# A change to a kernel

A Trainium2 kernel in Tile. Each change is traced through the code before it is run; then its result is given, and at the end why.

## The inputs

From the reference program:

~~~python
D_MODEL = 1024
BATCH = 1
SEQ = 512
DEPTH = 1
GRID_W = 64
CTX_LEN = 256
DN_HEADS = 8
DN_HEAD_DIM = 128
DN_WIDTH = DN_HEADS * DN_HEAD_DIM
SHORT_CONV = 5
CHUNK = 64
POOL_GROUPS = 4
POOL_WINDOWS = (2, 4, 8, 16)
POOL_WIDTH = D_MODEL
POOL_GROUP_DIM = POOL_WIDTH // POOL_GROUPS
D_MIX = DN_WIDTH + POOL_WIDTH
PROJ_SIZES = (3 * DN_WIDTH, 4 * DN_HEADS, DN_WIDTH, POOL_WIDTH, POOL_WIDTH)
D_PROJ = sum(PROJ_SIZES)
PROJ_SPLITS = tuple(int(s) for s in np.cumsum(PROJ_SIZES)[:-1])
EPS = 1e-6
DEPTH_2 = 2
N_HEADS = 8
HEAD_DIM = 64
ATTN_WIDTH = N_HEADS * HEAD_DIM
CONV_CH = 512
CONV_K = 31
D_FF = 2816
D_PLE = 256
Q_BLOCK = 128
FFN_RES = 0.5
Q0 = 0
K0 = Q0 + ATTN_WIDTH
V0 = K0 + ATTN_WIDTH
F0 = V0 + ATTN_WIDTH
C0 = F0 + N_HEADS
GA0 = C0 + 2 * CONV_CH
GC0 = GA0 + D_MODEL
IN_COLS = GC0 + D_MODEL
_drawn_inputs = setup_inputs
def setup_inputs(seed=0):
    out = dict(first_inputs(seed))
    for name, value in second_inputs(seed + 1).items():
        if name != "x":
            out[name + "_2"] = value
    return out
def setup_inputs(seed=0):
    import zlib
    import numpy as np
    out = dict(_drawn_inputs(seed))
    spreads = {}
    factors = {'ctx': 3.077, 'c_ctx': 3.66, 'b_mod': 4.848, 'conv_b_2': 3.861, 'g_ple_2': 5.145}
    for name, (base, spread) in spreads.items():
        noise = np.random.default_rng([zlib.crc32(name.encode()), seed]).standard_normal(out[name].shape)
        drawn = base * np.exp(spread * noise) if base else spread * noise
        out[name] = __import__('jax').numpy.asarray(drawn.astype(out[name].dtype))
    for name, factor in factors.items():
        out[name] = (out[name] * factor).astype(out[name].dtype)
    return out
~~~

## The kernel

This version passes the check below. Parts that the changes do not touch are left out, as marked.

~~~python
import numpy as np
from contextlib import ExitStack
import concourse.bass as bass
import concourse.tile as tile
from concourse import mybir
F32 = mybir.dt.float32
F32R = mybir.dt.float32r
AF = mybir.ActivationFunctionType
ALU = mybir.AluOpType
PSUM = bass.MemoryType.PSUM
P = 128
S = 512
D = 1024
KD = D // P
FF = 2816
NFF = FF // P
HALF = NFF // 2
GRP = 8
UNIT = 4
AHEAD = 3
ENG2 = dict(pe="v", dup="a", pt="vv")
BANKS2 = (4, 4)
TAPS0 = 12
TAPSV = 8
GATES0 = 1
FILL = (3, 4, 3, 0, 1, 2, 1, 2)
TAPS1 = (1, 1, 2, 1)
TAPS2 = 12
CONV_AT = 5
NEG = -float(2 ** 100)
EPS = 1e-6
# ... lines 32 to 34 left out
        def ffn(a, b):
            for half in range(2):
                for j in range(half * HALF, half * HALF + HALF):
                    for base in (0, FF):
                        o.extend((a, l, k * P, base + j * P) for k in range(KD))
                for m in range(KD):
                    o.extend((b, l, j * P, m * P) for j in range(half * HALF, half * HALF + HALF))
# ... lines 42 to 66 left out
def pack(order, arrays):
    ng = -(-len(order) // GRP)
    out = np.zeros((ng, P, GRP, P), np.float32)
    for i, (name, l, r, c) in enumerate(order):
        out[i // GRP, :, i % GRP, :] = arrays[name][l, r:r + P, c:c + P]
    return out.reshape(ng, P, GRP * P)
class Stream:
    def __init__(self, tc, pool, dram, order, whole=()):
        self.tc, self.nc, self.pool, self.dram, self.order, self.whole = tc, tc.nc, pool, dram, order, whole
        self.i = 0
        self.units = {}
        self.raw = {}
    def _load(self, u):
# ... lines 80 to 83 left out
        if g not in self.raw:
            self.raw = {g: self.pool.tile([P, GRP * P], F32, tag="wraw", name="wraw", bufs=3)}
# ... lines 86 to 91 left out
        hi = self.pool.tile([P, UNIT * P], F32R, tag="whi", name="whi", bufs=3)
        lo = self.pool.tile([P, UNIT * P], F32R, tag="wlo", name="wlo", bufs=3)
# ... lines 94 to 97 left out
    def get(self, key, n=1):
        assert self.order[self.i] == key, (self.i, self.order[self.i], key)
        u = self.i // UNIT
        assert (self.i + n - 1) // UNIT == u
        self._load(u)
        self._load(u + 1)
        self.units.pop(u - 1, None)
        hi, lo = self.units[u]
        o = (self.i % UNIT) * P
        self.i += n
        return hi[:, o:o + n * P], None if lo is None else lo[:, o:o + n * P]
    def group(self, dst):
        assert self.i % GRP == 0
        self.nc.sync.dma_start(dst, self.dram[self.i // GRP])
        self.i += GRP
class K:
    pass
def make_consts(tc, kk, cpool):
    nc = tc.nc
    kk.ident = cpool.tile([P, P], F32, name="ident")
    nc.gpsimd.memset(kk.ident, 0.0)
    nc.gpsimd.affine_select(out=kk.ident, in_=kk.ident, compare_op=ALU.not_equal, fill=1.0, base=0,
                            pattern=[[-1, P]], channel_multiplier=1)
    kk.ones = {}
    for n in (1024, 512):
        t = cpool.tile([P, P], F32, name=f"ones{n}")
        nc.vector.memset(t, 1.0 / n)
        kk.ones[n] = t
    kk.epsb = cpool.tile([P, 1], F32, name="epsb")
    nc.vector.memset(kk.epsb, EPS)
    kk.identr = cpool.tile([P, P], F32R, name="identr")
    nc.vector.tensor_copy(kk.identr, kk.ident)
def mm3(nc, ps, w, x, start, stop):
    wh, wl = w
    xh, xl = x
    nc.tensor.matmul(ps, lhsT=wh, rhs=xh, start=start, stop=False)
    nc.tensor.matmul(ps, lhsT=wh, rhs=xl, start=False, stop=False)
    nc.tensor.matmul(ps, lhsT=wl, rhs=xh, start=False, stop=stop)
def split_scaled(nc, hi, lo, src, scale):
    nc.scalar.activation(hi, src, AF.Copy, scale=scale)
    nc.vector.scalar_tensor_tensor(lo, src, scale, hi.bitcast(F32), op0=ALU.mult, op1=ALU.subtract)
def split(nc, hi, lo, src):
    nc.scalar.copy(hi, src)
    nc.vector.tensor_tensor(lo, src, hi.bitcast(F32), op=ALU.subtract)
def par_col(par, po, name, l, m, j=0):
    o = po[name][0] + (l * po[name][1] + m) * po[name][2] + j
    return par[:, o:o + 1]
def block2(tc, kk, W, h, xp, x0, sq0, p_t, par, out_t):
    nc = tc.nc
    with ExitStack() as ctx:
        cp = ctx.enter_context(tc.tile_pool(name="b2c", bufs=1))
        mp = ctx.enter_context(tc.tile_pool(name="b2m", bufs=1))
        gp = ctx.enter_context(tc.tile_pool(name="b2g", bufs=1))
        tp = ctx.enter_context(tc.tile_pool(name="b2t", bufs=1))
        sp = ctx.enter_context(tc.tile_pool(name="b2s", bufs=1))
        acc = ctx.enter_context(tc.tile_pool(name="b2a", bufs=BANKS2[0], space=PSUM))
        aux = ctx.enter_context(tc.tile_pool(name="b2u", bufs=BANKS2[1], space=PSUM))
        NB = 6
        CV = ("gh8", "gl8", "gh9", "gl9", "gh10", "gl10", "cy0", "cy1")
        po = kk.paroff
        def pcol(name, l, m, j=0):
            return par_col(par, po, name, l, m, j)
        def tmp(name="t", shape=(P, S), dt=F32):
            return tp.tile(list(shape), dt, tag="t", name=name, bufs=NB)
        def psum(name):
            return acc.tile([P, S], F32, tag="acc", name=name)
        def paux(name, shape=(P, S)):
            return aux.tile(list(shape), F32, tag="aux", name=name)
        qk2 = [[[cp.tile([66, S], F32R, name=f"{n}2{b}{i}") for n in "qk"] for i in range(2)] for b in range(2)]
# ... lines 167 to 171 left out
        maskr = cp.tile([P, P], F32R, name="maskr")
        mt = tmp("mt", (P, P))
        nc.gpsimd.memset(mt, 0.0)
        nc.gpsimd.affine_select(out=mt, in_=mt, compare_op=ALU.is_ge, fill=NEG, base=0,
                                pattern=[[-1, P]], channel_multiplier=1)
# ... lines 177 to 180 left out
        def mtile(i, name, dt=F32R):
            return mp.tile([P, S], dt, tag=f"m{i}", name=name)
        def prep(m, gname, l, alt=False):
            if alt:
                nx[0][m], nx[1][m] = mtile(2 * m, f"nh{m}"), mtile(2 * m + 1, f"nl{m}")
            else:
                nx[0][m] = xp.tile([P, S], F32R, tag=f"xh{m}", name=f"xh{m}")
                nx[1][m] = xp.tile([P, S], F32R, tag=f"xl{m}", name=f"xl{m}")
            split_scaled(nc, nx[0][m], nx[1][m], h[m], pcol(gname, l, m))
            sumsq(m)
            if m == KD - 1:
                xh[:], xl[:] = nx[0], nx[1]
        def sumsq(m):
            if m == 0:
                st.sq = tmp("sq")
                nc.scalar.activation(st.sq, h[m], AF.Square)
            else:
                t = tmp("sqm")
                nc.scalar.activation(t, h[m], AF.Square)
                nc.vector.tensor_tensor(st.sq, st.sq, t, op=ALU.add)
        def rstd(dst, ps, rows=P):
            s = tmp("rs")[:, :dst.shape[-1]]
            nc.scalar.activation(s, ps, AF.Sqrt, bias=kk.epsb)
            nc.vector.reciprocal(dst, s)
            nc.vector.scalar_tensor_tensor(s, dst, -0.5, dst, op0=ALU.mult, op1=ALU.mult)
            nc.vector.scalar_tensor_tensor(s, ps, EPS, s, op0=ALU.add, op1=ALU.mult)
            nc.vector.scalar_tensor_tensor(dst, s, 1.5, dst, op0=ALU.add, op1=ALU.mult)
        def norm(sq=None, n=1024):
            sq = st.sq if sq is None else sq
            ps = paux("ssps")
            nc.tensor.matmul(ps, lhsT=kk.ones[n], rhs=sq, start=True, stop=True)
            R = cp.tile([P, S], F32, tag="R", name="R", bufs=2)
            rstd(R, ps)
            return R
        def proj(name, l, col, ps=None, k_n=KD, x=None):
            ps = psum("pj") if ps is None else ps
            x = (xh, xl) if x is None else x
            for k in range(k_n):
                w = W.get((name, l, k * P, col))
                mm3(nc, ps, w, (x[0][k], x[1][k]), k == 0, k == k_n - 1)
            return ps
        def proj_steps(ps, name, l, col):
            for k in range(KD):
                mm3(nc, ps, W.get((name, l, k * P, col)), (xh[k], xl[k]), k == 0, k == KD - 1)
                yield
        def token_sums(sq):
            ps = paux("ts", (P, 8))
            for t in range(4):
                nc.tensor.matmul(ps[:, 2 * t:2 * t + 2], lhsT=sq[:, t * P:t * P + P], rhs=kk.ones[1024][:, 0:2],
                                 start=True, stop=True)
            return ps[:, ::2]
        def token_rstd(r, v):
            s = sp.tile([P, 4], F32, tag="ts", name="ts", bufs=2)
            nc.scalar.activation(s, v, AF.Sqrt)
            nc.vector.reciprocal(r, s)
            nc.vector.scalar_tensor_tensor(s, r, -0.5, r, op0=ALU.mult, op1=ALU.mult)
            nc.vector.tensor_tensor(s, v, s, op=ALU.mult)
            nc.vector.scalar_tensor_tensor(r, s, 1.5, r, op0=ALU.add, op1=ALU.mult)
        def spread(r):
            ps = paux("spread")
            for t in range(4):
                nc.tensor.matmul(ps[:, t * P:t * P + P], lhsT=r[:, t:t + 1].to_broadcast([P, P]), rhs=kk.ident,
                                 start=True, stop=True)
            return ps
        def first_norm():
            v = [sp.tile([P, 4], F32, name=f"fv{i}") for i in range(2)]
            r = [sp.tile([P, 4], F32, name=f"fr{i}") for i in range(2)]
# ... lines 248 to 255 left out
            R = cp.tile([P, S], F32, tag="R", name="R", bufs=2)
            nc.scalar.copy(R, spread(r[1]))
            def scale_h():
                Rh = tmp("Rh")
                nc.scalar.copy(Rh, spread(r[0]))
                for m in range(KD):
                    nc.vector.tensor_tensor(h[m], h[m], Rh, op=ALU.mult)
            return R, scale_h
        def ffn(l, wi, wo, after, first=False):
            if first:
                R, scale_h = first_norm()
            else:
                R = norm()
            for half in range(2):
                gh, gl = [], []
                for jj in range(HALF):
# ... lines 272 to 280 left out
                    g1 = gp.tile([P, S], F32R, tag=f"gh{jj}", name=f"gh{jj}")
                    g2 = gp.tile([P, S], F32R, tag=f"gl{jj}", name=f"gl{jj}")
# ... lines 283 to 295 left out
        def gt(i, hl, name):
            return gp.tile([P, S], F32R, tag=f"g{hl}{i}", name=name)
        def mixer(l, after):
            R = norm()
# ... lines 300 to 324 left out
            def dup(dst, src):
                if ENG2["dup"] == "a":
                    nc.scalar.copy(dst, src)
                elif ENG2["dup"] == "p":
                    nc.gpsimd.tensor_copy(dst, src)
                else:
                    nc.vector.tensor_copy(dst, src)
            def glu(cb):
                pa = proj("w_in_2", l, 1544 + cb * P)
                pb = proj("w_in_2", l, 1544 + 512 + cb * P)
                a = gp.tile([P, S], F32, tag=CV[cb], name="ca")
                nc.vector.tensor_tensor(a, pa, R, op=ALU.mult)
                b = tmp("cg")
                nc.vector.tensor_tensor(b, pb, R, op=ALU.mult)
                nc.scalar.activation(b, b, AF.Sigmoid)
                nc.vector.tensor_tensor(a, a, b, op=ALU.mult)
                ca.append(a)
            def conv_steps():
                for cb in range(4):
                    yy = gp.tile([P, S], F32, tag=CV[4 + cb], name="cy")
                    nc.vector.tensor_scalar(yy, ca[cb], pcol("conv_w", l, cb, 30), pcol("conv_b", l, cb),
                                            op0=ALU.mult, op1=ALU.add)
                    yield
                    for j in range(29, -1, -1):
                        s = 30 - j
                        nc.vector.scalar_tensor_tensor(yy[:, s:], ca[cb][:, :S - s], pcol("conv_w", l, cb, j),
                                                       yy[:, s:], op0=ALU.mult, op1=ALU.add)
                        yield
                    y.append(yy)
            conv = conv_steps()
            done = [0]
            def taps(n):
                while n > 0 and done[0] < 31 * len(ca):
                    next(conv)
                    done[0] += 1
                    n -= 1
                if done[0] == 124:
                    next(conv, None)
            def heads(hp, qk1, filler):
                rr = [slice(64 * i, 64 * i + 64) for i in range(2)]
                def fill(n):
                    for _ in range(n):
                        next(filler, None)
                pp = [[], []]
                for qb in range(4):
# ... lines 370 to 378 left out
                    for i, ps in enumerate(pss):
                        o = ps[:, :n]
                        nc.tensor.matmul(ps[:, qs], lhsT=kk.identr, rhs=maskr, start=False, stop=True)
                        sm = sp.tile([P, 4], F32, tag="sm", name="sm", bufs=4)
                        nc.vector.tensor_reduce(sm[:, 0:1], o, axis=mybir.AxisListType.X, op=ALU.max, negate=True)
                        pe = cp.tile([P, n], F32, tag=f"pe{qb}", name="pe", bufs=2)
                        nc.scalar.activation(pe, o, AF.Exp, bias=sm[:, 0:1], accum_out=sm[:, 1:2])
                        nc.vector.reciprocal(sm[:, 2:3], sm[:, 1:2])
                        if ENG2["pe"] == "a":
                            nc.scalar.activation(pe, pe, AF.Copy, scale=sm[:, 2:3])
                        else:
                            nc.vector.tensor_scalar(pe, pe, sm[:, 2:3], None, op0=ALU.mult)
# ... lines 391 to 393 left out
                for kb in range(4):
                    n = S - kb * P
                    pts = []
                    for i in range(2):
# ... lines 398 to 404 left out
                        pts.append(t)
                    fill(FILL[4 + kb])
                    for i, r in enumerate(rr):
                        nc.tensor.matmul(po_[r, kb * P:], lhsT=vt[kb][:, hp * P + 64 * i:hp * P + 64 * i + 64], rhs=pts[i],
# ... lines 409 to 417 left out
            Rt = sp.tile([P, 8], F32, tag="Rt", name="Rt")
            rstd(Rt, pst)
            vps = [psum(f"v{t}") for t in range(4)]
            for k in range(KD):
                wh, wl = W.get(("w_in_2", l, k * P, 1024), 4)
                for t in range(4):
                    ts = slice(t * P, t * P + P)
                    nc.tensor.matmul(vps[t], lhsT=xh[k][:, ts], rhs=wh, start=k == 0, stop=False)
                    nc.tensor.matmul(vps[t], lhsT=xl[k][:, ts], rhs=wh, start=False, stop=False)
                    nc.tensor.matmul(vps[t], lhsT=xh[k][:, ts], rhs=wl, start=False, stop=k == KD - 1)
            vt = [mtile(t, f"vt{t}", F32) for t in range(4)]
            for t in range(4):
                nc.scalar.activation(vt[t], vps[t], AF.Copy, scale=Rt[:, 2 * t:2 * t + 1])
            taps(TAPSV)
            pf = proj("f_2", l, 0)
# ... lines 433 to 437 left out
            nc.scalar.activation(e, z, AF.Abs)
            nc.scalar.activation(e, e, AF.Exp, scale=-1.0)
            nc.scalar.activation(e, e, AF.Ln, bias=1.0)
            nc.vector.scalar_tensor_tensor(e, z, 0.0, e, op0=ALU.min, op1=ALU.subtract, reverse1=True)
            c = tmp("c")[0:72]
            nc.vector.tensor_tensor_scan(c, e, e, 0.0, op0=ALU.add, op1=ALU.max)
            cs.append(cp.tile([72, S], F32R, tag="cs", name="cs"))
# ... lines 445 to 447 left out
            def gate_steps(i):
                pg = psum("pj")
                yield from proj_steps(pg, "w_in_2", l, 2568 + i * P)
                g = tmp("ga")
                nc.vector.tensor_tensor(g, pg, R, op=ALU.mult)
                nc.scalar.activation(g, g, AF.Sigmoid)
                gates.append(g)
            def gate(i):
                for _ in gate_steps(i):
                    pass
            def first_gates():
                for i in range(GATES0):
                    yield from gate_steps(i)
# ... lines 461 to 516 left out
        def ple(l, after):
            R = norm()
            pr = [gp.tile([P, S], F32, tag=f"gh{8 + k}", name="pr") for k in range(2)]
# ... lines 520 to 549 left out
        v = sp.tile([P, 4], F32, name="lv")
        r = sp.tile([P, 4], F32, name="lr")
        nc.vector.tensor_scalar(v, token_sums(st.sq), EPS, None, op0=ALU.add)
        token_rstd(r, v)
        R = spread(r)
# ... lines 555 to 559 left out
def blocks(v, n):
    v = np.asarray(v)
    return np.ascontiguousarray(v.reshape(-1, n, P).transpose(2, 0, 1).reshape(P, -1))
def par_block2(a):
    cols, off, at = [], {}, 0
    def add(name, arr, nb, nj):
        nonlocal at
        cols.append(arr)
        off[name] = (at, nb, nj)
        at += arr.shape[1]
# ... lines 570 to 580 left out
def arrays2(a):
    f = np.zeros((2, D, P), np.float32)
    f[:, :, 0:8] = f[:, :, 64:72] = np.asarray(a["w_in_2"])[:, :, 1536:1544]
    r = {k: np.asarray(a[k]) for k in ("w_ff1_in_2", "w_ff1_out_2", "w_in_2", "w_attn_out_2", "w_conv_out_2", "w_out_2",
                           "w_ff2_in_2", "w_ff2_out_2", "w_ple_gate_2", "w_ple_proj_2")}
    r["f_2"] = f
    return r
NX = 512
NCX = 256
NT = NX + NCX
AX = mybir.AxisListType.X
NH = 8
AB_AT = 4
TILED = (1, 1, 0, 0)
LOADS = 'xxxxxxxxccwwwQQKKwwwQQKKww'
PAIRS = [[2 * i, 2 * i + 1, 2 * i + 8, 2 * i + 9] for i in range(4)]
MODACT = 1
STEPS = 'kzmpvcqwf'
BANKS = (3, 2, 3)
ENG = {'uc': 'a', 'ux': 'a', 'kN': 'a', 'vN': 'a', 'B': 'a', 'new': 'a', 'y1': 'a', 'O': 'a', 'y2': 'a', 'S': 'a', 'up': 'a', 'sq': 'v', 'fs': 'v'}
TAIL = ('g4', 'm', 'z', 'c', 'i0', 'd0', 'i1', 'g0', 'o0', 'd1', 'o1', 'f', 'i2', 'd2', 'o2', 'i3', 'd3', 'o3')
POOLS = (2, 4, 8, 16)
def order1():
    o = []
    def rows(name, col, n=KD, r=0):
        o.extend((name, 0, r + k * P, col) for k in range(n))
    def z(hd):
        rows("w_in", 3104 + hd * P)
    def mod(bs):
        for k in range(KD):
            o.extend(("w_mod", 0, k * P, b * P) for b in bs)
# ... lines 612 to 622 left out
    def pool_in(g):
        for e in range(2):
            rows("w_in", 4128 + (2 * g + e) * P)
# ... lines 626 to 644 left out
def arrays1(a):
    ab = np.zeros((1, D, P), np.float32)
    w = np.asarray(a["w_in"])
    ab[:, :, 0:32] = w[:, :, 3072:3104]
    return {"w_mod": np.asarray(a["w_mod"]), "ab": ab, "w_in": w,
            "pool_w": np.asarray(a["pool_w"]).reshape(1, D, 256), "w_out": np.asarray(a["w_out"])}
def par_block1(a):
    cols, off, at = [], {}, 0
    def add(name, arr):
        nonlocal at
        cols.append(np.asarray(arr, np.float32))
        off[name] = at
        at += arr.shape[1]
# ... lines 658 to 668 left out
def pool_counts():
    out = np.zeros((4, 8, 64), np.float32)
    for g, w in enumerate(POOLS):
        def n(m):
            i = np.arange(m)
            return np.clip(i - w // 2 + w, 0, m) - np.clip(i - w // 2, 0, m)
        out[g] = 1.0 / (n(8)[:, None] * n(64)[None, :])
    return out.reshape(4, 512)
def block1(tc, kk, W, h, xp, hp, xt, ctxt, par1, po, rcnt, prep2):
    nc = tc.nc
    with ExitStack() as ctx:
        cp = ctx.enter_context(tc.tile_pool(name="b1c", bufs=1))
        tp = ctx.enter_context(tc.tile_pool(name="b1t", bufs=1))
        sp = ctx.enter_context(tc.tile_pool(name="b1o", bufs=1))
        dp = ctx.enter_context(tc.tile_pool(name="b1d", bufs=2, space=bass.MemoryType.DRAM))
        acc = ctx.enter_context(tc.tile_pool(name="b1a", bufs=BANKS[0], space=PSUM))
        mis = ctx.enter_context(tc.tile_pool(name="b1m", bufs=BANKS[1], space=PSUM))
        chn = ctx.enter_context(tc.tile_pool(name="b1s", bufs=BANKS[2], space=PSUM))
        par = sp.tile([P, par1.shape[1]], F32, name="par1")
        nc.sync.dma_start(par, par1)
        def pcol(name, i=0, n=1):
            return par[:, po[name] + i:po[name] + i + n]
        def tmp(name="t", shape=(P, S), dt=F32):
            return tp.tile(list(shape), dt, tag="t", name=name, bufs=5)
        def scaled(key, dst, src, scale=None):
            if ENG[key] == "v":
                if scale is None:
                    nc.vector.tensor_copy(dst, src)
                else:
                    nc.vector.tensor_scalar(dst, src, scale, None, op0=ALU.mult)
            elif scale is None:
                nc.scalar.copy(dst, src)
            else:
                nc.scalar.activation(dst, src, AF.Copy, scale=scale)
        def pacc(name):
            return acc.tile([P, S], F32, tag="acc", name=name)
        def pchn(name):
            return chn.tile([P, S], F32, tag="chn", name=name)
        def pmis(name):
            return mis.tile([P, S], F32, tag="mis", name=name)
        def triangle(dst, op, fill, pattern, base=0, cm=1, init=0.0):
            nc.gpsimd.memset(dst, init)
            nc.gpsimd.affine_select(out=dst, in_=dst, compare_op=op, fill=fill, base=base,
                                    pattern=pattern, channel_multiplier=cm)
        cons = {}
        for d in range(2):
            t = tmp("tri", (P, P))
            triangle(t, ALU.is_ge, 0.0, [[1, P] if d == 0 else [-1, P]], cm=-1 if d == 0 else 1, init=1.0)
            cons["tri", d] = t
            m = tmp("m", (P, P))
            triangle(m, ALU.is_ge, NEG, [[1, P] if d == 0 else [-1, P]], cm=-1 if d == 0 else 1)
            mr = cp.tile([P, P], F32R, name=f"maskr{d}")
            nc.vector.tensor_copy(mr, m)
            cons["maskr", d] = mr
        for b in (16, 32, 64):
            g = 64 // b
            mk = cp.tile([P, P], F32, name=f"mk{b}")
            mv = mk.rearrange("p (g t b) -> p g t b", t=2, b=b)
            nc.gpsimd.memset(mk, -1.0)
            for t in range(2):
                lo = b if t == 0 else 0
                nc.gpsimd.affine_select(out=mv[:, :, t], in_=mv[:, :, t], compare_op=ALU.is_ge, fill=0.0, base=-lo,
                                        pattern=[[-2 * b, g], [0, b]], channel_multiplier=1)
                nc.gpsimd.affine_select(out=mv[:, :, t], in_=mv[:, :, t], compare_op=ALU.is_ge, fill=0.0, base=lo + b - 1,
                                        pattern=[[2 * b, g], [0, b]], channel_multiplier=-1)
            cons["mk", b] = mk
        onesm = cp.tile([P, P], F32, name="onesm")
        nc.vector.memset(onesm, 1.0)
        zs = sp.tile([80, 16], F32R, name="zsel")
        zt = tmp("zt", (80, 16))
        nc.gpsimd.memset(zt, 0.0)
        for base in (0, -64):
            nc.gpsimd.affine_select(out=zt, in_=zt, compare_op=ALU.not_equal, fill=1.0, base=base,
                                    pattern=[[-1, 16]], channel_multiplier=1)
        nc.vector.tensor_copy(zs, zt)
        DD = []
        for i in range(1):
            lt = cp.tile([112, 16, 16], F32, name=f"Lt{i}")
            nc.gpsimd.memset(lt, 0.0)
            xx = cp.tile([112, 16, 16], F32, name=f"Xx{i}")
            nc.gpsimd.memset(xx, 0.0)
            nc.gpsimd.affine_select(out=xx, in_=xx, compare_op=ALU.not_equal, fill=1.0, base=0,
                                    pattern=[[1, 16], [-1, 16]], channel_multiplier=0)
            DD.append((lt, xx))
        cm = sp.tile([P, 2 * KD + 30], F32, name="cm")
        nc.vector.memset(cm, 0.0)
        for i, nme in enumerate(("c", "cc")):
            nc.scalar.activation(cm[:, i:2 * KD:2], pcol(nme, 0, 8), AF.Silu)
        sum4 = sp.tile([P, 2], F32, name="sum4")
        nc.gpsimd.memset(sum4, 0.0)
        for base in range(0, -P, -32):
            nc.gpsimd.affine_select(out=sum4, in_=sum4, compare_op=ALU.not_equal, fill=1.0, base=base,
                                    pattern=[[-1, 2]], channel_multiplier=1)
        modv = sp.tile([P, 24, 2], F32, name="modv")
        def modulation(bs, tiled, tiles):
            ps = pacc("mod")
            n = P if tiled else 2
            for k in range(KD):
                w = tiles(k)
                if tiled:
                    o = k % 4 * 32
                    nc.tensor.matmul(ps[o:o + 32], lhsT=cm[:, 2 * k:2 * k + 32], rhs=w, start=k < 4, stop=k >= 4)
                else:
                    nc.tensor.matmul(ps[0:2], lhsT=cm[:, 2 * k:2 * k + 2], rhs=w, start=k == 0, stop=k == KD - 1)
            row = tmp("mrow")[0:n]
            with tc.high_priority():
# ... lines 775 to 778 left out
                for j in (0, 2):
                    nc.vector.tensor_tensor(modv[:, bs[j]:bs[j] + 2], pm[:, 2 * j:2 * j + 4].rearrange("p (a b) -> p a b", b=2),
                                            pcol("b_mod", bs[j], 2).unsqueeze(2).to_broadcast([P, 2, 2]), op=ALU.add)
        raw = [[], []]
        mods = []
        for c in LOADS:
            if c == "x":
                m = len(raw[0])
                t = cp.tile([P, NX], F32, tag=f"o{m}", name=f"raw{m}")
                nc.sync.dma_start(t, xt[m * P:m * P + P, :])
                raw[0].append(t)
            elif c == "c":
                m = len(raw[1])
                t = cp.tile([P, 4, NCX], F32, tag="P", name=f"rawc{m}", bufs=2)
                nc.sync.dma_start(t, ctxt[m * P:m * P + 4 * P, :].rearrange("(m p) n -> p m n", p=P))
                raw[1].extend(t[:, j] for j in range(4))
            else:
                if c == "w":
                    t = W.pool.tile([P, 8 * P], F32, tag="wraw", name="mw", bufs=3)
                else:
                    t = cp.tile([P, 12 * P if c == "Q" else 8 * P], F32, tag="QK" if c == "K" else c, name="mw", bufs=2)[:, :8 * P]
                W.group(t)
                mods.append(t)
        def newton(r, v, s):
            nc.vector.scalar_tensor_tensor(s, r, -0.5, r, op0=ALU.mult, op1=ALU.mult)
            nc.vector.tensor_tensor(s, v, s, op=ALU.mult)
            nc.vector.scalar_tensor_tensor(r, s, 1.5, r, op0=ALU.add, op1=ALU.mult)
        def squares(i):
            R, n = raw[i], (NX, NCX)[i]
            sq = sp.tile([P, NT + 6], F32, tag=f"u{n // NX}", name="sq")[:, :n]
            nc.scalar.activation(sq, R[0], AF.Square)
            for m in range(1, KD):
                t = tmp("sqm")[:, :n]
                nc.scalar.activation(t, R[m], AF.Square)
                nc.vector.tensor_tensor(sq, sq, t, op=ALU.add)
            return sq
        def normalize(i, sq):
# ... lines 816 to 826 left out
            for c in range(nt):
                nc.tensor.matmul(pr[:, c * P:c * P + P], lhsT=r[:, c:c + 1].to_broadcast([P, P]), rhs=kk.ident, start=True, stop=True)
            for m in range(KD):
                nc.vector.tensor_tensor(R[m], R[m], pr, op=ALU.mult)
        A = sp.tile([P, KD, 2], F32, name="A")
        xh, xl, ch_, cl_ = [], [], [], []
        def modulated(m):
            nc.vector.tensor_scalar(A[:, m], modv[:, KD + m], 1.0, pcol("gain", m), op0=ALU.add, op1=ALU.mult)
            for i, n in ((1, NCX), (0, NX)):
                t = raw[i][m]
                if MODACT > i:
                    nc.scalar.activation(t, t, AF.Identity, scale=A[:, m, i:i + 1], bias=modv[:, m, i:i + 1])
                else:
                    nc.vector.tensor_scalar(t, t, A[:, m, i:i + 1], modv[:, m, i:i + 1], op0=ALU.mult, op1=ALU.add)
                if i == 0:
                    a = xp.tile([P, S], F32R, tag=f"xh{m}", name=f"xh{m}")
                    b = xp.tile([P, S], F32R, tag=f"xl{m}", name=f"xl{m}")
                    xh.append(a)
                    xl.append(b)
                else:
                    ab_ = hp.tile([P, S], F32R, tag=f"h{m}", name=f"cx{m}")
# ... lines 848 to 851 left out
        def first_modulation(i):
            modulation(PAIRS[i], TILED[i], lambda k: mods[4 * i + k // 2][:, k % 2 * 4 * P:(k % 2 + 1) * 4 * P])
# ... lines 854 to 862 left out
        def project(col, with_ctx, name="w_in"):
            px = pacc("px")
            pc = pacc("pc")[:, :NCX] if with_ctx else None
            for k in range(KD):
                w = W.get((name, 0, k * P, col))
                if with_ctx:
                    mm3(nc, pc, w, (ch_[k], cl_[k]), k == 0, k == KD - 1)
                mm3(nc, px, w, (xh[k], xl[k]), k == 0, k == KD - 1)
            return px, pc
        def chunk(tc_, tx_, c):
            return tc_[:, c * P:c * P + P] if c < 2 else tx_[:, c * P - NCX:c * P - NCX + P]
# ... lines 874 to 881 left out
        def gcol(name):
            return sp.tile([P, 6, 16], F32, name=name)
        z, e, g_ = (tmp(n)[:, :96].rearrange("p (c r) -> p c r", r=16) for n in ("gz", "ge", "gg"))
        beta = gcol("beta")
        ea = sp.tile([P, 16], F32, name="ea")
        nc.scalar.activation(ea, pcol("a_log", 0, 16), AF.Exp)
        nc.vector.tensor_tensor(z, ptv[:, :, 0:16], pcol("dt_bias", 0, 16).unsqueeze(1).to_broadcast([P, 6, 16]), op=ALU.add)
        nc.scalar.activation(beta, ptv[:, :, 16:32], AF.Sigmoid)
        nc.scalar.activation(e, z, AF.Abs)
        nc.scalar.activation(e, e, AF.Exp, scale=-1.0)
        nc.scalar.activation(e, e, AF.Ln, bias=1.0)
        nc.vector.scalar_tensor_tensor(e, z, 0.0, e, op0=ALU.max, op1=ALU.add)
        nc.vector.scalar_tensor_tensor(g_, e, -1.0, ea.unsqueeze(1).to_broadcast([P, 6, 16]), op0=ALU.mult, op1=ALU.mult)
        pg = pmis("G")
        for d in range(2):
            nc.tensor.matmul(pg[:, d * 48:d * 48 + 48], lhsT=cons["tri", d], rhs=g_[:, :, 8 * d:8 * d + 8], start=True, stop=True)
        nc.tensor.matmul(pg[:, 96:192], lhsT=onesm, rhs=g_, start=True, stop=True)
        G, negG, eG, negeG, etail, egl = (gcol(n) for n in ("G", "negG", "eG", "negeG", "etail", "egl"))
        for d in range(2):
            nc.vector.tensor_copy(G[:, :, 8 * d:8 * d + 8], pg[:, d * 48:d * 48 + 48].rearrange("p (c r) -> p c r", r=8))
        gl = pg[:, 96:192].rearrange("p (c r) -> p c r", r=16)
        nc.vector.tensor_scalar(negG, G, -1.0, None, op0=ALU.mult)
        nc.scalar.activation(eG, G, AF.Exp)
        nc.vector.tensor_scalar(negeG, eG, -1.0, None, op0=ALU.mult)
        nc.vector.tensor_tensor(etail, gl, G, op=ALU.subtract)
        nc.scalar.activation(etail, etail, AF.Exp)
        nc.scalar.activation(egl, gl, AF.Exp)
        G2 = tmp("G2")[:, :480].rearrange("p (c r) -> p c r", r=80)
        nc.vector.memset(G2, 0.0)
        Gr = sp.tile([P, 6, 16], F32R, name="Gr")
# ... lines 912 to 914 left out
        GT = cp.tile([80, NT], F32R, name="GT")
# ... lines 916 to 921 left out
        for i in range(4):
            u = sp.tile([P, NT + 6], F32, tag=f"u{i}", name=f"u{i}")
            for o in (0, NCX + 2, NT + 4):
                nc.gpsimd.memset(u[:, o:o + 2], 0.0)
            us[i] = u
        turn = [0]
        def conv5(px, pc, blk, dst):
# ... lines 929 to 938 left out
            t = sp.tile([P, NT + 2], F32, tag="cv", name="cv", bufs=1)[:, :n]
            w = [pcol("conv_w", blk * 5 + j) for j in range(5)]
            nc.scalar.activation(t, u[:, lo:lo + n], AF.Copy, scale=w[2])
            for j in (0, 1, 3, 4):
                nc.vector.scalar_tensor_tensor(t, u[:, lo + j - 2:lo + j - 2 + n], w[j], t, op0=ALU.mult, op1=ALU.add)
# ... lines 944 to 948 left out
        def tok(c):
            o = c * P + (2 if c >= 2 else 0)
            return slice(o, o + P)
        def k_in(hd):
# ... lines 953 to 956 left out
            st.kN = cp.tile([P, 6, P], F32, tag="kN", name="kN", bufs=2)
# ... lines 958 to 962 left out
            ss = sp.tile([P, 4, 6], F32, tag="ssk", name="ssk", bufs=2)
# ... lines 964 to 977 left out
            st.ga = sp.tile([P, 2, 6, 2], F32, tag="ga", name="ga", bufs=2)
            rec = ss[:, 2].unsqueeze(2).to_broadcast([P, 6, 2])
            nc.vector.tensor_tensor(st.ga[:, 0], beta[:, :, hd::8], rec, op=ALU.mult)
            nc.vector.tensor_tensor(st.ga[:, 1], st.ga[:, 0], etail[:, :, hd::8], op=ALU.mult)
            st.rn = ss[:, 1]
            return st
        def v_in(st):
            hd = st.hd
            px, pc = project(2048 + hd * P, True)
            vT = conv5(px, pc, 16 + hd, None)
            st.v = cp.tile([P, 6, P], F32, tag="vN", name="vN", bufs=2)
            for a, b in ((0, 2), (2, 6)):
                pt = pmis("vNp")
                for c in range(a, b):
                    nc.tensor.transpose(pt[:, (c - a) * P:(c - a) * P + P], vT[:, tok(c)], kk.ident)
                for c in range(a, b):
                    scaled("vN", st.v[:, c], pt[:, (c - a) * P:(c - a) * P + P], st.rn[:, c:c + 1])
        def q_in(st):
            hd = st.hd
            px, _ = project(hd * P, False)
            st.qT = cp.tile([P, NX], F32, tag="qT", name="qT", bufs=2)
            conv5(px, None, hd, st.qT)
            qs = tmp("qsq")
            nc.scalar.activation(qs, st.qT, AF.Square)
            pq = pmis("ssq")
            for c in range(4):
                nc.tensor.matmul(pq[:, 2 * c:2 * c + 2], lhsT=qs[:, c * P:c * P + P], rhs=onesm[:, 0:2], start=True, stop=True)
            st.sq = sp.tile([P, 4], F32, tag="ssq", name="ssq", bufs=2)
            nc.vector.tensor_scalar(st.sq, pq[:, 0:8:2], EPS, P * EPS, op0=ALU.add, op1=ALU.mult)
        def pre(st):
# ... lines 1008 to 1010 left out
            for d in range(2):
                r = 8 * d + hd
                e = cp.tile([P, 6, P], F32, tag="E", name="E", bufs=2)
                E.append(e)
                for a, b in ((0, 2), (2, 6)):
                    n = (b - a) * P
                    ps = pmis("Ep")
                    nc.tensor.matmul(ps[:, :n], lhsT=zs[:, r:r + 1].to_broadcast([80, P]), rhs=GT[:, a * P:b * P],
                                     start=True, stop=False)
                    nc.tensor.matmul(ps[:, :n].rearrange("p (c r) -> p c r", r=P), lhsT=kk.identr,
                                     rhs=cons["maskr", d].unsqueeze(1).to_broadcast([P, b - a, P]), start=False, stop=True)
                    for c in range(a, b):
                        nc.scalar.activation(e[:, c], ps[:, (c - a) * P:(c - a) * P + P], AF.Exp, bias=negG[:, c, r:r + 1])
            st.B = cp.tile([P, 6, P], F32, tag="B", name="B", bufs=2)
            for c in range(6):
                scaled("B", st.B[:, c], E[1][:, c], st.ga[:, 0, c, 1:2])
            for c in range(6):
# ... lines 1028 to 1033 left out
            db = dp.tile([6, 8, 16, 16], F32, tag="db", name="db")
# ... lines 1035 to 1042 left out
            T = tmp("T")[0:112, :256].rearrange("p (r c) -> p r c", c=16)
            for i in range(1, 16):
                nc.vector.tensor_tensor(T[:, :i, :i], lt[:, i, :i].unsqueeze(2).to_broadcast([112, i, i]), X[:, :i, :i], op=ALU.mult)
                nc.vector.tensor_reduce(X[:, i, :i], T[:, :i, :i].rearrange("p j c -> p c j"), axis=AX, op=ALU.add, negate=True)
            XT = tmp("XT")[0:112, :256].rearrange("p (r c) -> p r c", c=16)
            nc.vector.tensor_copy(XT, X.rearrange("p r c -> p c r"))
            st.P = cp.tile([P, 6, 2, P], F32, tag="P", name="Pm", bufs=2)
            st.Q = cp.tile([P, 6, 2, P], F32, tag="Q", name="Qm", bufs=2)
            for dst, f, w in ((st.P, (1, XT), (0, X)), (st.Q, (0, X), (1, XT))):
                dq = dp.tile([6, 2, 8, 16, 16], F32, tag="dq", name="dq")
                for p0, (t, y) in ((0, f), (64, w)):
                    nc.sync.dma_start(dq[:, t].rearrange("m b r c -> m b (r c)"), y[p0:p0 + 48].rearrange("p r c -> p (r c)"))
                nc.gpsimd.memset(dst, 0.0)
                fl = dst.rearrange("p c t r -> p (c t) r")
                for b in range(8):
                    s = slice(16 * b, 16 * b + 16)
                    nc.sync.dma_start(fl[s, :, s], dq[:, :, b].rearrange("m t r c -> r (m t) c"))
        def weights(st):
            st.QK = cp.tile([P, 2, 4, P], F32, tag="QK", name="QK", bufs=2)
            ps = pmis("QKp")
            for c in range(4):
                nc.tensor.matmul(ps[:, c * P:c * P + P], lhsT=st.kT[:, tok(2 + c)], rhs=st.qT[:, c * P:c * P + P], start=True, stop=True)
            for d in range(2):
                nc.vector.tensor_tensor(st.QK[:, d], st.E[d][:, 2:6], ps.rearrange("p (c r) -> p c r", r=P), op=ALU.mult)
        def merge(st):
            for b in (16, 32, 64):
                g = 64 // b
                def alt(t, c):
                    base = t[:, c, 0, 0:b]
                    return bass.AP(tensor=base.tensor, offset=base.offset, ap=[base.ap[0], [2 * b, g], [P + b, 2], [1, b]])
                for m0 in (0, 3):
                    Xt = tp.tile([P, 3, P], F32, tag="Xt", name="Xt", bufs=2)
# ... lines 1075 to 1078 left out
                    nc.vector.tensor_tensor(Xt, pX[:, :384].rearrange("p (m r) -> p m r", r=P),
                                            cons["mk", b].unsqueeze(1).to_broadcast([P, 3, P]), op=ALU.mult)
                    for m in range(3):
                        o = slice(m * P, m * P + P)
                        nc.tensor.matmul(pP[:, o], lhsT=Xt[:, m], rhs=alt(st.P, m0 + m), start=True, stop=True)
                    if b < 64:
                        new = tp.tile([P, 3, P], F32, tag="new", name="new", bufs=2)
# ... lines 1086 to 1097 left out
        def chains(st):
            hd = st.hd
            kc = [st.kT[:, tok(c)] for c in range(6)]
            O = cp.tile([P, 4, P], F32, tag="O", name="O", bufs=1)
            st.O = O
            SS = [cp.tile([P, P], F32, tag=f"S{d}", name="S", bufs=1) for d in range(2)]
            order = ((0, 1, 2, 3, 4, 5), (1, 0, 5, 4, 3, 2))
            seen = set()
            for i in range(6):
                for d in range(2):
# ... lines 1108 to 1114 left out
                    if i > 0:
# ... lines 1116 to 1120 left out
                        rhs = tp.tile([P, P], F32, tag="rhs", name="rhs", bufs=2)
                        nc.vector.scalar_tensor_tensor(rhs, pa, negeG[:, c, r:r + 1], st.v[:, c], op0=ALU.mult, op1=ALU.add)
                    else:
                        rhs = st.v[:, c]
                    nc.tensor.matmul(py, lhsT=st.P[:, c, 1 - d], rhs=rhs, start=True, stop=True)
                    if i < 5:
                        y2 = tp.tile([P, P], F32, tag="y2", name="y2", bufs=2)
# ... lines 1128 to 1131 left out
                        else:
                            nc.vector.scalar_tensor_tensor(Sd, Sd, egl[:, c, r:r + 1], pa, op0=ALU.mult, op1=ALU.add)
                    if isx:
                        y1 = tp.tile([P, P], F32, tag="y1", name="y1", bufs=2)
                        scaled("y1", y1, py, st.ga[:, 0, c, d:d + 1])
                        if c in seen:
                            nc.vector.scalar_tensor_tensor(O[:, x], pb, eG[:, c, r:r + 1], O[:, x], op0=ALU.mult, op1=ALU.add)
                        else:
                            scaled("O", O[:, x], pb, eG[:, c, r:r + 1])
                            seen.add(c)
                        nc.tensor.matmul(po_, lhsT=st.QK[:, d, x], rhs=y1, start=True, stop=True)
                        nc.vector.tensor_tensor(O[:, x], O[:, x], po_, op=ALU.add)
        oT = []
        def finish(st, z):
            f = sp.tile([P, 4, 4], F32, tag="f", name="f", bufs=2)
# ... lines 1147 to 1159 left out
        def zproj(hd):
            px, _ = project(3104 + hd * P, False)
            t = cp.tile([P, S], F32, tag=f"o{hd}", name="zd")
            nc.scalar.activation(t, px, AF.Silu)
            return t
# ... lines 1165 to 1187 left out
        for m in range(KD):
            t = hp.tile([P, S], F32, tag=f"h{m}", name=f"h{m}")
            nc.sync.dma_start(t, xt[m * P:m * P + P, :])
            h.append(t)
        ups = [sp.tile([P, NT + 6], F32, tag=f"u{2 + e}", name="up")[:, :640].rearrange("p (r c) -> p r c", c=80) for e in range(2)]
        cns = [cp.tile([P, 6, P], F32, tag="E", name="cn", bufs=2).rearrange("p c r -> p (c r)")[:, :640].rearrange("p (r c) -> p r c", c=80)
               for _ in range(2)]
        qt = cp.tile([P, 1536], F32, tag="Q", name="rows", bufs=2)
        rows = qt[:, :1024].rearrange("p (r c) -> p r c", c=64)
        rns = [sp.tile([P, 14, 64], F32, tag="cv", name="rn0", bufs=1),
               cp.tile([P, 14, 64], F32, tag="B", name="rn1", bufs=2)]
        yl2 = cp.tile([P, 2, S], F32R, tag="QK", name="yl2", bufs=2)
        dt = cp.tile([P, 3, S], F32R, tag="P", name="dsp", bufs=2)
        dsp = ((dt[:, 0], dt[:, 1]), (dt[:, 2], yl2[:, 0]))
        yt = cp.tile([P, 3, S], F32R, tag="Q", name="ysp", bufs=2)
        yp = ((yt[:, 0], yt[:, 1]), (yt[:, 2], yl2[:, 1]))
        boxes = [t.rearrange("p (r c) -> p r c", c=64) for t in (qt[:, 1024:], cp.tile([P, S], F32, tag="qT", name="box", bufs=2))]
        zps = [cp.tile([P, 6, P], F32, tag=t, name="zp", bufs=2).rearrange("p c r -> p (c r)")[:, :S] for t in ("kN", "vN")]
        for t in ups:
            nc.gpsimd.memset(t, 0.0)
        nc.gpsimd.memset(rows, 0.0)
        def pool_in(g):
            w = POOLS[g]
            rc = tmp("rcn")
            nc.sync.dma_start(rc, rcnt[g:g + 1, :].to_broadcast([P, S]))
            for e in range(2):
                px, _ = project(4128 + (2 * g + e) * P, False)
                up = ups[e]
                scaled("up", up[:, :, 8:72], px.rearrange("p (r c) -> p r c", c=64))
# ... lines 1217 to 1227 left out
                if w == 16:
# ... lines 1229 to 1231 left out
                    nc.vector.tensor_tensor(v4[:, 6:7], v4[:, 4:5], v4[:, 5:6], op=ALU.add)
                    summed = v4[:, 6:7].to_broadcast([P, 8, 64])
                else:
                    cur, off, lo, hi_, k = rows, 4, -(w // 2), 8 + w // 2 - 1, 1
# ... lines 1236 to 1250 left out
        def pool_mid(g):
            for e in range(2):
                px, _ = project(5152 + (2 * g + e) * P, False)
                nc.scalar.activation(zps[e], px, AF.Silu)
            for e in range(2):
                zp = zps[e]
                py = pacc("py")
                for c in range(2):
                    mm3(nc, py, W.get(("pool_w", 0, g * 256 + c * P, e * P)), dsp[c], c == 0, c == 1)
                nc.vector.scalar_tensor_tensor(zp, py, pcol("pool_scale", 2 * g + e), zp, op0=ALU.mult, op1=ALU.mult)
                split(nc, *yp[e], zp)
        def pool_out(g):
            for m in range(KD):
                ps = pacc("wo")
                for k in range(2):
                    mm3(nc, ps, W.get(("w_out", 0, 1024 + (2 * g + k) * P, m * P)), yp[k], k == 0, k == 1)
                nc.vector.scalar_tensor_tensor(h[m], ps, modv[:, 16 + m, 0:1], h[m], op0=ALU.mult, op1=ALU.add)
# ... lines 1268 to 1287 left out
        for tag, n, nb in (("P", 3, 2), ("P", 3, 2), ("Q", 3, 2), ("QK", 2, 2), ("QK", 2, 2), ("E", 1, 2), ("E", 1, 2), ("B", 1, 2)):
            t = cp.tile([P, n, S], F32R, tag=tag, name="os", bufs=nb)
# ... lines 1290 to 1295 left out
        sq1 = kk.sqp.tile([P, S], F32, tag="sq1", name="sq1")
        sq2 = kk.sqp.tile([P, S], F32, tag="sq2", name="sq2")
        for m in range(KD):
# ... lines 1299 to 1302 left out
            for dst, sc in ((sq1, 1.0), (sq2, pcol("final_gain", m))):
                t = dst if m == 0 else tmp("sqo")
                nc.scalar.activation(t, h[m], AF.Square, scale=sc)
                if m:
                    nc.vector.tensor_tensor(dst, dst, t, op=ALU.add)
# ... lines 1308 to 1310 left out
def tile_main(tc, xt, ctxt, w1, w2, p1, p2, rcnt, pt, out_t, off1, off2):
    nc = tc.nc
    with ExitStack() as ctx:
        cp = ctx.enter_context(tc.tile_pool(name="cp", bufs=1))
        wp = ctx.enter_context(tc.tile_pool(name="wp", bufs=1))
        hp = ctx.enter_context(tc.tile_pool(name="hp", bufs=1))
        xp = ctx.enter_context(tc.tile_pool(name="xp", bufs=1))
        kk = K()
        kk.sqp = cp
        kk.paroff = off2
        make_consts(tc, kk, cp)
        par = cp.tile([P, p2.shape[1]], F32, name="par2")
# ... lines 1323 to 1327 left out
        def prep(m):
            a = xp.tile([P, S], F32R, tag=f"xh{m}", name=f"xh{m}")
            b = xp.tile([P, S], F32R, tag=f"xl{m}", name=f"xl{m}")
            split_scaled(nc, a, b, h[m], par_col(par, off2, "g_ff1", 0, m))
            x0[0].append(a)
            x0[1].append(b)
# ... lines 1334 to 1351 left out
def kernel(**inputs):
    import concourse.bacc as _bacc
    from concourse.bass_utils import run_bass_kernel_spmd as _run
    arrays, off1, off2 = host_arrays(inputs)
    nc = _bacc.Bacc("TRN2", target_bir_lowering=False, num_devices=1)
    args, feed = [], {}
    for name, a in arrays.items():
        feed[f"in_{name}_dram"] = a
        args.append(nc.dram_tensor(f"in_{name}_dram", a.shape, mybir.dt.from_np(a.dtype), kind="ExternalInput").ap())
    args.append(nc.dram_tensor("out_0_dram", (D, S), F32, kind="ExternalOutput").ap())
# ... lines 1362 to 1367 left out
~~~

## The check

Each version is built for the chip and then run in the instruction-level simulator with its race detector on. The run must end, and the outputs must be finite and agree with the reference within bounds. A version can fail by a data race, a semaphore race, a deadlock, NaN or inf, wrong values, a read of memory that it has not written, or a refusal by the build. The simulator fills memory that was never written with NaN and refuses most reads of bytes that still belong to an earlier tile. Tile gives a tile its slot at its first write; tiles of one tag take their slots in the order in which the code first writes them, while other ready work may be reordered; a deadlock over slots is found when the kernel is built.

## Change 1, to the kernel above

~~~diff
--- before.py
+++ after.py
@@ -715,11 +715,6 @@
             t = tmp("tri", (P, P))
             triangle(t, ALU.is_ge, 0.0, [[1, P] if d == 0 else [-1, P]], cm=-1 if d == 0 else 1, init=1.0)
             cons["tri", d] = t
-            m = tmp("m", (P, P))
-            triangle(m, ALU.is_ge, NEG, [[1, P] if d == 0 else [-1, P]], cm=-1 if d == 0 else 1)
-            mr = cp.tile([P, P], F32R, name=f"maskr{d}")
-            nc.vector.tensor_copy(mr, m)
-            cons["maskr", d] = mr
         for b in (16, 32, 64):
             g = 64 // b
             mk = cp.tile([P, P], F32, name=f"mk{b}")
@@ -896,11 +891,10 @@
         for d in range(2):
             nc.tensor.matmul(pg[:, d * 48:d * 48 + 48], lhsT=cons["tri", d], rhs=g_[:, :, 8 * d:8 * d + 8], start=True, stop=True)
         nc.tensor.matmul(pg[:, 96:192], lhsT=onesm, rhs=g_, start=True, stop=True)
-        G, negG, eG, negeG, etail, egl = (gcol(n) for n in ("G", "negG", "eG", "negeG", "etail", "egl"))
+        G, eG, negeG, etail, egl = (gcol(n) for n in ("G", "eG", "negeG", "etail", "egl"))
         for d in range(2):
             nc.vector.tensor_copy(G[:, :, 8 * d:8 * d + 8], pg[:, d * 48:d * 48 + 48].rearrange("p (c r) -> p c r", r=8))
         gl = pg[:, 96:192].rearrange("p (c r) -> p c r", r=16)
-        nc.vector.tensor_scalar(negG, G, -1.0, None, op0=ALU.mult)
         nc.scalar.activation(eG, G, AF.Exp)
         nc.vector.tensor_scalar(negeG, eG, -1.0, None, op0=ALU.mult)
         nc.vector.tensor_tensor(etail, gl, G, op=ALU.subtract)
@@ -1016,11 +1010,12 @@
                     n = (b - a) * P
                     ps = pmis("Ep")
                     nc.tensor.matmul(ps[:, :n], lhsT=zs[:, r:r + 1].to_broadcast([80, P]), rhs=GT[:, a * P:b * P],
-                                     start=True, stop=False)
-                    nc.tensor.matmul(ps[:, :n].rearrange("p (c r) -> p c r", r=P), lhsT=kk.identr,
-                                     rhs=cons["maskr", d].unsqueeze(1).to_broadcast([P, b - a, P]), start=False, stop=True)
+                                     start=True, stop=True)
                     for c in range(a, b):
-                        nc.scalar.activation(e[:, c], ps[:, (c - a) * P:(c - a) * P + P], AF.Exp, bias=negG[:, c, r:r + 1])
+                        nc.scalar.activation(e[:, c], ps[:, (c - a) * P:(c - a) * P + P], AF.Relu, scale=-1.0, bias=G[:, c, r:r + 1])
+                nc.scalar.activation(e, e, AF.Exp, scale=-1.0)
+                nc.gpsimd.affine_select(out=e, in_=e, compare_op=ALU.is_ge, fill=0.0, base=0,
+                                        pattern=[[0, 6], [1 - 2 * d, P]], channel_multiplier=2 * d - 1)
             st.B = cp.tile([P, 6, P], F32, tag="B", name="B", bufs=2)
             for c in range(6):
                 scaled("B", st.B[:, c], E[1][:, c], st.ga[:, 0, c, 1:2])
~~~

### Trace

1. The diff in order.
 - Hunk 1 drops, for d = 0 and 1, the temporary `m` (tag "t", 5 slots), the `cp` tile `maskr{d}`, its copy, and the dictionary entry `cons["maskr", d]`.
 - Hunk 2 drops the `negG` column [P, 6, 16] from the `gcol` tuple, and the DVE instruction that wrote it.
 - Hunk 3, in `pre`, alters PSUM tag "mis" and SBUF tag "E": the select matmul now has `stop=True`, and the mask matmul is gone. The per-chunk Exp becomes Relu with `scale=-1.0` and `bias=G[...]`. One Exp over the whole `e` [P, 6, P] and one GpSimd `affine_select` in place follow.

2. Tag "t" after hunk 1. The old order of first writes was tri0, m0, tri1, m1, zt; the new one is tri0, tri1, zt. Question: can the shifted order strand a later temporary? The two `tri` tiles live until the `pg` matmuls. Between them and `pg` come zt, the `sqm` tiles, `mrow`, and then `gz`, `ge`, `gg`. At the gate code the printed live set is tri0, tri1 and at most two of z, e, g_ (z has its last reader before g_ is first written), which is four out of five, both before and after the change. `m0` and `m1` had their last reader in `nc.vector.tensor_copy(mr, m)`, so neither was held at that point. Slots come from a free pool, and removing two short-lived tiles only relaxes the demand. Temporaries in the left-out lines keep their order. No new wait arises here.

3. Removed names. `cons["maskr", d]` had one printed reader, the mask matmul, which is removed. `negG` had one printed reader, the Exp bias, which is replaced. The left-out lines 912 to 914, 1008 to 1010, 1028 to 1033 and others could name either one, but are not printed, so nothing is concluded from them. `kk.identr` is still made in `make_consts` and read in `heads`. The `maskr` in block2 is its own tile. The generator unpacks five names into five targets: G, eG, negeG, etail, egl. The count agrees.

4. The PSUM group. `ps = pmis("Ep")` is [P, 512], one bank. For (a, b) = (0, 2), n = 256; for (2, 6), n = 512. The one matmul `lhsT=zs[:, r:r + 1].to_broadcast([80, P]), rhs=GT[:, a * P:b * P]` has `start=True, stop=True` and writes columns 0 to n. The Relu reads (c - a) * P to (c - a) * P + P: for c = 0, 0 to 128; for c = 1, 128 to 256; for c = 5, 384 to 512. Every read column is written. The Trainium skill's PSUM page states that a matmul with the first flag overwrites its outputs, so no stale sum enters. Removing the second matmul leaves no group unfinished.

5. The arithmetic before the mask. Column r of `zs` has ones at partitions r and 64 + r, so `ps[p, j]` is the sum of two rows of GT for that head and direction, the same term that the old Exp read. Old: exp(ps + mask - G_p). New: Relu(-1 * ps + G_p), then exp(-1 * that). The skill's ScalarE page gives func(scale * in + bias), so the first step is max(G_p - ps, 0) and the second is exp(min(ps - G_p, 0)). The sign of the bias is right: it is G, no longer negG, because the scale is negative.

6. Does the clamp at zero change kept entries? `g_` is -1 * e * ea, with e a softplus (max(z, 0) + ln(1 + exp(-|z|))) and ea an exponential, so g_ ≤ 0. For d = 0, `tri` keeps column - partition ≥ 0, so the matmul gives G[m] as the sum of g over k ≤ m. Kept entries have j ≥ p: G_j - G_p is a sum of g over p + 1 to j, which is ≤ 0. For d = 1, `tri` keeps partition - column ≥ 0, so G[m] is the sum over k ≥ m. Kept entries have j ≤ p: G_j - G_p is the sum over j to p - 1, again ≤ 0. On the diagonal the difference is zero up to rounding. The clamp can only take off a rounding excess above zero there. Kept values agree.

7. The mask geometry. Old `m` for d = 0: pattern [[1, P]], cm = -1, keep where j - p ≥ 0, else NEG. New for d = 0: `[1 - 2 * d, P]` = [1, P], `channel_multiplier` = 2 * 0 - 1 = -1, with [0, 6] for the chunk: keep where j - p ≥ 0, fill 0.0. Spot values: p = 0, j = 0 keeps; p = 5, j = 3 gives -2, filled; p = 127, j = 127 keeps. For d = 1: [-1, P], multiplier +1: keep where p - j ≥ 0, matching the old `[[-1, P]]`, cm = 1. Old masked entries were exp of about -2^100, which is 0, as the fill is now.

8. Could the unmasked intermediate overflow? In the masked half G_j - G_p is positive, and a plain exponential could grow large. Relu sends G_p - ps < 0 to 0, so exp gives 1 there before the fill. In the kept half the argument is ≤ 0, and underflow to zero is harmless. No inf and no NaN can arise from finite G.

9. Operands. `G[:, c, r:r + 1]` is a [P, 1] fp32 SBUF pointer, the same shape as the old `negG` slice. Its writers are the two copies for d = 0 and 1, covering columns 0:8 and 8:16 of all six chunks, so r = 8 * d + hd lies in written bytes. `G` comes from `gcol`, in pool `sp`, with its own name and `bufs=1`, so it is not recycled by another printed tile. `e` is SBUF and fp32, legal for GpSimd; no PSUM operand reaches it. The pattern has two free dimensions, 6 and P, for a tile [P, 6, P]; a zero step is already used in the `mk` selects, `[0, b]`. In-place select is the form that `triangle` uses.

10. Whole-tile coverage. `nc.scalar.activation(e, e, AF.Exp, scale=-1.0)` sits after the (a, b) loop, inside the d loop. By then c = 0, 1 and c = 2 to 5 have been written, so all 768 columns are defined. Placed inside the inner loop it would have exponentiated twice; the indentation matches `for a, b`, so it runs once per d.

11. Order of access. ScalarE Relu to Exp on `e` is a same-engine read after write; Exp to select, and select to the readers (`scaled("B", ...)` on ScalarE, `weights` on DVE), cross engines. All go through the tile `e`, so Tile emits the waits. The skill's GpSimd page warns that a Pool instruction reading partitions which another core wrote just before may be stale. The select reads and writes the same partitions, and its input comes from ScalarE, so that hazard does not apply.

12. Slot cycle for "E". Two slots serve E[0] and E[1] per head; the next head's first write is the c = 0 Relu, where it was the c = 0 Exp. It waits on the last readers of the older pair, as before. The GpSimd select waits only on the Exp of the same tile, and the later `memset(dst, 0.0)` of st.P and st.Q comes after it in code. The new edge points forward in program order, so no loop is made. SBUF demand falls by `maskr` and `negG`.

13. Weighing. The riskiest new access is the in-place GpSimd select over `e`; it is closed by the `[1 - 2 * d, P]` and `2 * d - 1` terms matching the old masks, and by the tile dependence to the readers. The residue is a left-out reader of a removed name. The forecast is that the version passes.

Verdict before the run: it passes the check (chance of passing: 92 in 100).

### Result

The version passed the check. It also gave the right result on a Trainium2 chip.

## Why change 1 passed

A near version produced NaN or inf:

~~~text
NonfiniteError: dt.float32@Ep_708_set:[[512, 128], [1, 128]]_acted has 4536 nonfinite elements, 27.685546875%
~~~

From that version to this one:

~~~diff
--- before.py
+++ after.py
@@ -892,9 +892,8 @@
             nc.tensor.matmul(pg[:, d * 48:d * 48 + 48], lhsT=cons["tri", d], rhs=g_[:, :, 8 * d:8 * d + 8], start=True, stop=True)
         nc.tensor.matmul(pg[:, 96:192], lhsT=onesm, rhs=g_, start=True, stop=True)
-        G, negG, eG, negeG, etail, egl = (gcol(n) for n in ("G", "negG", "eG", "negeG", "etail", "egl"))
+        G, eG, negeG, etail, egl = (gcol(n) for n in ("G", "eG", "negeG", "etail", "egl"))
         for d in range(2):
             nc.vector.tensor_copy(G[:, :, 8 * d:8 * d + 8], pg[:, d * 48:d * 48 + 48].rearrange("p (c r) -> p c r", r=8))
         gl = pg[:, 96:192].rearrange("p (c r) -> p c r", r=16)
-        nc.vector.tensor_scalar(negG, G, -1.0, None, op0=ALU.mult)
         nc.scalar.activation(eG, G, AF.Exp)
         nc.vector.tensor_scalar(negeG, eG, -1.0, None, op0=ALU.mult)
@@ -1014,5 +1013,6 @@
                                      start=True, stop=True)
                     for c in range(a, b):
-                        nc.scalar.activation(e[:, c], ps[:, (c - a) * P:(c - a) * P + P], AF.Exp, bias=negG[:, c, r:r + 1])
+                        nc.scalar.activation(e[:, c], ps[:, (c - a) * P:(c - a) * P + P], AF.Relu, scale=-1.0, bias=G[:, c, r:r + 1])
+                nc.scalar.activation(e, e, AF.Exp, scale=-1.0)
                 nc.gpsimd.affine_select(out=e, in_=e, compare_op=ALU.is_ge, fill=0.0, base=0,
                                         pattern=[[0, 6], [1 - 2 * d, P]], channel_multiplier=2 * d - 1)
~~~

With the mask matmul gone, PSUM holds the raw row term for both halves of each 128 x 128 block. In the half that the mask later drops, `ps` minus G is a sum of -g_, so it is positive and can be large. The line that keeps this safe is `AF.Relu, scale=-1.0, bias=G[:, c, r:r + 1]`: it forms max(G - ps, 0), so `nc.scalar.activation(e, e, AF.Exp, scale=-1.0)` sees no positive argument and gives at most 1. Kept entries have ps - G ≤ 0, because `g_` is never positive and `tri` accumulates it in the matching direction, so the clamp leaves them alone up to rounding. The `affine_select` then fills the dropped half with 0.0, where the old NEG gave exp of a huge negative number.

The near version has the same single matmul and the same select, but applies `AF.Exp, bias=negG[:, c, r:r + 1]` straight to the unmasked sum. Its message names the activated `Ep` tile, [[512, 128], [1, 128]], with 4536 nonfinite elements, 27.685546875% of 16384. That is part of one 128 x 128 block, likely the far entries of the dropped half, where the exponential overflows before the select can overwrite it.

The trace in hindsight. The forecast was right. Step 8 decided it: it asked whether the unmasked half could overflow and closed it with the Relu; the near version's message confirms that a plain Exp there does. Steps 6 and 7 carry the rest, the sign of the kept sums and the two select patterns.

Step 2's live count covers printed lines only, and step 3 left open a reader of `negG` or `cons["maskr", d]` in lines not shown; the pass settles both, since a deadlock over slots or a missing name would have stopped the build. The doubt about the select's ordering in step 11 is settled for the simulator, and the chip run gave the right result as well.

To carry over. When a mask added before an exponential is replaced by a select after it, check the sign and size of the exponent in the entries to be dropped, and that something bounds it before the exponential.
